# A change to a kernel

A Trainium2 kernel in raw Bass. Each change is traced through the code before it is run; then its result is given, and at the end why.

## The inputs

From the reference program:

~~~python
D_MODEL = 1024
BATCH = 1
SEQ = 256
DEPTH = 2
HEAD_DIM = 64
N_HEADS_A = 4
N_HEADS_B = 4
N_HEADS_C = 4
N_HEADS_D = 4
N_KV_D = 2
DIFF_DIM = HEAD_DIM // 2
IDX_HEADS = 8
IDX_DIM = 64
TOPK_MAX = 256
WINDOW = 128
BLOCK = 128
D_FF = 4 * D_MODEL
D_PLE = 256
ROPE_THETA = 10000.0
EPS = 1e-6
NEG_INF = -1e30
MIX_WIDTH = (N_HEADS_A + N_HEADS_B + N_HEADS_C + N_HEADS_D) * HEAD_DIM
SPLIT_WIDTHS = (
    N_HEADS_A * HEAD_DIM, N_HEADS_A * HEAD_DIM, N_HEADS_A * HEAD_DIM,
    IDX_HEADS * IDX_DIM, IDX_DIM, IDX_HEADS,
    N_HEADS_B * HEAD_DIM, N_HEADS_B * HEAD_DIM, N_HEADS_B * HEAD_DIM,
    N_HEADS_B,
    N_HEADS_C * HEAD_DIM, N_HEADS_C * HEAD_DIM, N_HEADS_C * HEAD_DIM,
    N_HEADS_D * HEAD_DIM, N_KV_D * HEAD_DIM, N_KV_D * HEAD_DIM,
)
D_IN = sum(SPLIT_WIDTHS)
D_MIX = D_MODEL
A_DIM = D_MIX // 4
A_GROUPS = 4
A_CHUNK = 128
B_HEAD_DIM = 128
B_DIM = D_MIX // 2
B_HEADS = B_DIM // B_HEAD_DIM
B_CONV = 4
B_CHUNK = 64
C_HEAD_DIM = 64
C_QBLOCK = 128
def setup_inputs(seed=0):
    out = dict(first_inputs(seed))
    for name, value in second_inputs(seed + 1).items():
        if name != "x":
            out[name + "_2"] = value
    return out
def setup_inputs(seed=0):
    import zlib
    import numpy as np
    out = dict(_drawn_inputs(seed))
    spreads = {}
    factors = {'lambda_q2': 3.304,
     'a_ln_g_2': 25.028,
     'a_ln_b_2': 28.665,
     'a_bs_2': 7.547,
     'b_norm_g_2': 14.982}
    for name, (base, spread) in spreads.items():
        noise = np.random.default_rng([zlib.crc32(name.encode()), seed]).standard_normal(out[name].shape)
        drawn = base * np.exp(spread * noise) if base else spread * noise
        out[name] = __import__('jax').numpy.asarray(drawn.astype(out[name].dtype))
    for name, factor in factors.items():
        out[name] = (out[name] * factor).astype(out[name].dtype)
    return out
~~~

## The kernel

This version passes the check below. Parts that the changes do not touch are left out, as marked.

~~~python
import math
from contextlib import ExitStack
import numpy as np
import concourse.bass as bass
from concourse import mybir
F32 = mybir.dt.float32
F32R = mybir.dt.float32r
I32 = mybir.dt.int32
U32 = mybir.dt.uint32
ALU = mybir.AluOpType
ACT = mybir.ActivationFunctionType
AX_X = mybir.AxisListType.X
P = 128
D = 1024
S = 256
NTB = S // P
KT = D // P
# ... lines 18 to 28 left out
D_Q, D_K, D_V, D_IN = 2892, 3148, 3276, 3404
# ... lines 30 to 32 left out
DK = 128
CHUNK = 64
LEVELS = 6
FF2 = 2816
FT2 = FF2 // P
CH2 = 256
NCH2 = FF2 // CH2
NE = 8
N_TAPS = DEPTH * 4 * 12
ALPHA = (2.0 * DEPTH) ** 0.25
R = 5
H = 4
LEAD = 4
SLOT = 2048
HALF = FF2 // 2
JT = HALF // P
UNITS_E = 6 * KT
assert JT * D == KT * HALF and 16 * HALF == (R + H) * SLOT + 2 * KT * S
CT_N = 2 * NE + 2
# ... lines 52 to 74 left out
    for tb in range(NTB):
# ... lines 76 to 104 left out
        self.sem, self.made, self.seen = sem, 0, {}
    def next(self, who, n=1):
        self.seen[who] = self.seen.get(who, 0) + n
        return self.seen[who]
def build(nc, at, n_const, const_d, w, out_d):
# ... lines 110 to 112 left out
    def sig(name):
        return Signal(ctx.enter_context(nc.semaphore(name)))
# ... lines 115 to 130 left out
    xTh, xTl = xT[:, 0], xT[:, 1]
    X = sb("X", [P, NTB, D])
    XN = sb("XN", [P, NTB, D])
    VEC = sb("VEC", [P, 2, D])
    ARENA_N = 17472
    arena_base = padded_to(LINE)
    ARENA = sb("ARENA", [P, ARENA_N])
# ... lines 138 to 144 left out
    POS = sb("POS", [P, NTB], I32)
    IDX = sb("IDX", [P, NTB, 8], U32)
    FLAG = sb("FLAG", [P, 2], I32)
# ... lines 148 to 150 left out
    G = ctx.enter_context(nc.psum_tensor("G", [P, 6, 512], F32))
    T = [G[:, 4 + i, :] for i in range(2)]
    Sp = ctx.enter_context(nc.psum_tensor("Sp", [P, 2, 512], F32))
# ... lines 154 to 156 left out
    ident = c("ident")
# ... lines 158 to 168 left out
    ssq, ms, rstd = small(2), small(2), small(2)
# ... lines 170 to 183 left out
    mv = small(4).rearrange("p (t n) -> p t n", t=2)
    def ar(o, n):
        assert o + n <= ARENA_N, (o, n)
        return ARENA[:, o:o + n]
    PROJ = ar(0, NTB * D_IN).rearrange("p (t n) -> p t n", t=NTB)
# ... lines 189 to 218 left out
    RSIN32 = ROT[:, 320:384].rearrange("p (t n) -> p t n", t=2)
    ANG = ar(0, 96).rearrange("p (t n) -> p t n", t=2)
# ... lines 221 to 226 stand in the diff
    HBT = XN[:, :, :].rearrange("p b (m s) -> p b m s", m=4)
    PLETh = parts_at("PLETh", arena_base, 64 * S, [P, 2, S])
    PLETl = parts_at("PLETl", arena_base, 66 * S, [P, 2, S])
    PLR = ar(0, NTB * D).rearrange("p (t n) -> p t n", t=NTB)
# ... lines 231 to 265 left out
    HS = ar(2 * FT2 * S, 2 * NTB * CH2).rearrange("p (b t n) -> p b t n", b=2, t=NTB)
    HB2 = ar(2 * FT2 * S + 1024, 2 * NTB * CH2).rearrange("p (b t n) -> p b t n", b=2, t=NTB)
# ... lines 268 to 274 left out
    ACC = ar(om + 512, NTB * D).rearrange("p (t n) -> p t n", t=NTB)
# ... lines 276 to 285 left out
    CW = ar(om + 4608 + 64, NTB * CT_N).rearrange("p (t e) -> p t e", t=NTB)
# ... lines 287 to 296 left out
    COUNTS, TOTALS = G[:, 2, 0:2 * NE], G[:, 5, 0:NE]
    x_loaded = [sig("x_loaded0"), sig("x_loaded1")]
# ... lines 299 to 304 stand in the diff
    misc_used = sig("misc_used")
    w_in_slot = [Signal(ctx.enter_context(nc.semaphore(f"w_in_slot{i}"))) for i in range(R)]
    w_hi, w_lo = sig("w_high_part"), sig("w_low_part")
    w_used = sig("w_used")
    g_half = sig("g_first_half")
    x_full = [sig("x_full0"), sig("x_full1")]
    x_hi = [sig("x_high0"), sig("x_high1")]
    x_taken = [sig("x_taken0"), sig("x_taken1")]
# ... lines 313 to 315 left out
    s_ssq, s_rstd, xn_ready = sig("ssq_ready"), sig("rstd_ready"), sig("xn_ready")
# ... lines 317 to 320 left out
    dstep, astep, pstep = sig("dve_step"), sig("act_step"), sig("pool_step")
# ... lines 322 to 338 left out
    silu_ready, hb_ready = sig("silu_ready"), sig("hidden_ready")
# ... lines 340 to 342 left out
    out_done = sig("out_written")
    m_flag, f_out, f_r, f_p = sig("overflow_flag"), sig("result_ready"), sig("final_dve"), sig("final_pool")
# ... lines 345 to 347 left out
    m_i, m_u, m_t, m_x = sig("e_token_of_slot"), sig("e_slots_known"), sig("e_token_of_slot_taken"), sig("e_token_rows")
    x_stored = sig("rows_of_x_stored")
# ... lines 350 to 355 stand in the diff
    n_use = {"pe": 0, "dve": 0, "act": 0}
    g_dve_in = [[], []]
    vec_free = []
    block = ctx.enter_context(nc.Block())
    def step(eng, ins, s):
        ins.then_inc(s.sem, 1)
        s.made += 1
        eng.wait_ge(s.sem, s.made)
    def uses_pieces(W, pieces):
        uses, c0 = [[], []], 0
        for n0, n1 in pieces:
# ... lines 367 to 384 left out
    assert sorted(x for ch in IN_CHUNKS for x in ch) == [(0, 512), (512, 768), (768, 1280), (1280, 1792), (1792, 2304), (2304, 2816), (2816, 3328), (3328, D_IN)]
# ... lines 386 to 390 left out
    TILES = []
# ... lines 392 to 396 left out
        for n0 in range(0, D_FF, 512):
# ... lines 398 to 409 left out
    def floats_of(use):
        return sum(m * D if c0 is None else 4 * m for _, c0, m in use)
    def slot_cols_of(buf, slot, width):
# ... lines 413 to 418 stand in the diff
            def load(dst, src):
                sp.dma_start(dst, src, allow_slow_non_contiguous=True).then_inc(loaded.sem, 16)
# ... lines 421 to 431 left out
            sp.dma_start(TAPS, w["conv_w_2"].rearrange("l j (b p) -> (l j b) p", p=P)).then_inc(rows_loaded.sem, 16)
# ... lines 433 to 442 stand in the diff
            if n >= R:
                sp.wait_ge(w_used.sem, n - R + 1)
            width = sum(x[2] for x in use)
            for src, c0, m in use:
                dst = slot_rows_of(ring, n % R, m) if c0 is None else slot_cols_of(ring, n % R, width)[:, :, c0:c0 + m]
                sp.dma_start(dst, src).then_inc(w_in_slot[n % R].sem, 16)
# ... lines 449 to 451 left out
        def expert(i, e):
            ds = bass.ds(e, 1)
            for j in range(UNITS_E):
                u, c0 = j % KT, HALF * (j // (2 * KT) % 2)
                sp.wait_ge(w_used.sem, i * UNITS_E + (U0 + j - KT + 1))
# ... lines 457 to 461 left out
                sp.dma_start(e_raw[:, u, :], src).then_inc(e_slot[u].sem, 16)
        sp.wait_ge(w_used.sem, U0)
        with sp.Fori(0, NE) as i:
            expert(i, i)
        sp.wait_ge(m_flag.sem, 1)
        over = sp.value_load(FLAG[0:1, 0:1], min_val=0, max_val=1)
        with sp.If(over > 0):
            with sp.Fori(NE, 2 * NE) as i:
# ... lines 470 to 476 stand in the diff
        if kind == "a":
# ... lines 478 to 523 left out
    def _(pe):
        n_t, n_x, n_p = [0, 0], [0, 0], [0, 0]
# ... lines 526 to 538 left out
        def weights_low(slots):
            pe.wait_ge(w_lo.sem, slots[2] + 1)
# ... lines 541 to 545 left out
        def product(out, ah, al, bh, bl, start, stop, **kw):
            pe.matmul(out, ah, bh, start=start, stop=False, **kw)
            pe.matmul(out, ah, bl, start=False, stop=False, **kw)
            return pe.matmul(out, al, bh, start=False, stop=stop, **kw)
# ... lines 550 to 555 left out
        def chunk_made(banks, by, times=1):
# ... lines 557 to 563 left out
        def transposes(i, pairs, parts=False, act_takes=False, other=False):
# ... lines 565 to 571 left out
            t_free[i] = (x_taken[i] if parts else p_taken if act_takes else t_taken[i], n[i])
            last.then_inc((x_full[i] if parts else p_full if act_takes else t_full[i]).sem, 1)
        def all_evacuated():
            for i in range(2):
                bank_free_t(i)
        def token_transposes(src, tb, ready):
# ... lines 578 to 588 stand in the diff
            bh, bl = slot_rows_of(ring_hi, slots[0], m), slot_rows_of(ring_lo, slots[1], m)
            toks = slice(tb * P, (tb + 1) * P)
            for q in groups:
                k, h = q // 2, q % 2
                cs = slice(h * 512, (h + 1) * 512)
                last = product(out[:, h, :], ah[:, k0 + k, toks], al[:, k0 + k, toks], bh[:, k, cs], bl[:, k, cs],
# ... lines 595 to 598 left out
        def lead(src, ready, part, banks_of, slots_per_half, tail, after_first=None, ahead=1):
            slots = []
# ... lines 601 to 626 left out
            for j in range(LEAD):
# ... lines 628 to 638 left out
                else:
                    last = part(slots[j], j, 1, range(4), product)
                last.then_inc(w_used.sem, 1)
        def first_cols(src, ready, widths, by, times=1, by2=None, ahead=1):
            lead(src, ready, lambda slots, j, tb, groups, product: cols_tile(slots, j % 2, tb, widths[j // 2], 2 * (j // 2) + tb, groups, product),
# ... lines 644 to 655 stand in the diff
            for tb in range(NTB):
                chunk_made([2 * tb, 2 * tb + 1], by)
        def product_rows(ah, al, n_tiles, by, behind, tail, rows_made=None):
            banks_free(range(4))
            for t in range(n_tiles - LEAD):
                if rows_made:
                    rows_made(t)
                slots = weights()
                for tb in range(NTB):
                    last = rows_tile(slots, 2, ah, al, 2 * t, 2 * n_tiles, tb, g_of(tb))
                last.then_inc(w_used.sem, 1)
# ... lines 667 to 669 left out
            slots = []
            for tb in range(NTB):
                for j in range(LEAD):
# ... lines 673 to 681 left out
                    if tb:
                        last.then_inc(w_used.sem, 1)
# ... lines 684 to 686 left out
        def product_tokens(src, ready, by, tail, after_first=None):
# ... lines 688 to 690 left out
        def turns(n, bank):
            for _ in range(n):
                pe.transpose(bank[:, 0:P], ident, ident)
        pe.wait_ge(c_loaded[0].sem, 16)
        for l in range(DEPTH):
            def xn_block(tb):
# ... lines 697 to 707 stand in the diff
                if isinstance(col, tuple):
                    return IKD[:, {A_IK: 0, D_K: 1, D_K + 64: 2}[col[1]], tb, :]
                return PROJ[:, tb, col:col + P]
            def head_transposes(i, first, n):
                transposes(i, [(T[i][:, k * S + tb * P:k * S + tb * P + P], head_source(first + k, tb)) for k in range(n) for tb in range(NTB)],
# ... lines 713 to 725 left out
            for i in range(2, 5):
                b = 2 * (i % 2)
                banks_free([b, b + 1])
                for j in range(2):
                    slots = weights()
                    for tb in range(NTB):
                        last = cols_tile(slots, j, tb, 512, b + tb)
                    last.then_inc(w_used.sem, 1)
# ... lines 734 to 759 left out
            def last_columns(j, tb):
                bank = Sp[:, j // 2, :] if tb else G[:, 2 - 2 * (j // 2), :]
                width = widths[j // 2]
                bh, bl = slot_cols_of(ring_hi, last_cols[j][0], width), slot_cols_of(ring_lo, last_cols[j][1], width)
                toks = slice(tb * P, (tb + 1) * P)
# ... lines 765 to 984 left out
        for l in range(DEPTH):
# ... lines 986 to 1163 left out
            if l == 0:
                def hidden2(ch):
                    pe.wait_ge(hb_ready.sem, hb_ready.next("pe"))
                    i = ch % 2
                    transposes(i, [(T[i][:, k * 256 + tb * P:k * 256 + tb * P + P], HB2[:, i, tb, k * P:(k + 1) * P])
                                   for k in range(2) for tb in range(NTB)], parts=True)
# ... lines 1170 to 1181 stand in the diff
            for k in ks:
                if low:
                    last = pe.matmul(ROUTE[:, tb, 0, :], xTl[:, k, toks], RWh[:, k, :], start=False, stop=k == KT - 1, skip_group_check=True)
                else:
                    last = pe.matmul(ROUTE[:, tb, :, :], xTh[:, k, toks], RWS[:, k, :], start=k == 0, stop=False, skip_group_check=True)
# ... lines 1187 to 1205 left out
        pe.wait_ge(x_hi[1].sem, n_x[1])
# ... lines 1207 to 1216 left out
        def gather_half(bank, half):
            g4 = G[:, bank, :].rearrange("p (k j) -> p k j", k=4)
            for k in range(4):
                cs = slice((4 * half + k) * P, (4 * half + k + 1) * P)
# ... lines 1221 to 1232 left out
        def scatter(tb):
            for h in range(2):
                cs = slice(h * 512, (h + 1) * 512)
# ... lines 1236 to 1311 left out
        n_all = pe.value_load(FLAG[0:1, 1:2], min_val=NE, max_val=2 * NE)
        pe.wait_ge(m_gd.sem, n_all + 1)
        for h in range(2):
            pe.wait_ge(z_l.sem, h + 1)
            cs = slice(h * 512, (h + 1) * 512)
# ... lines 1317 to 1322 left out
    def _(act):
        n_t, n_x = [0], [0, 0]
        slot_count = [0] * R
        n_hi = [0]
        def high_parts(upto):
            while n_hi[0] < min(upto, U0):
                n = n_hi[0]
                n_hi[0] += 1
                m = floats_of(TILES[n])
                slot_count[n % R] += 16 * len(TILES[n])
                act.wait_ge(w_in_slot[n % R].sem, slot_count[n % R])
                if n >= H:
                    act.wait_ge(w_used.sem, n - H + 1)
                nc.scalar.activation(ring_hi[:, n % H, 0:m], ring[:, n % R, 0:m], ACT.Copy).then_inc(w_hi.sem, 1)
        def met(n, ahead=H - 1):
            n_use["act"] += n
            high_parts(n_use["act"] + ahead)
        def full(n, ahead=H - 1):
# ... lines 1341 to 1345 left out
        def evac(dst):
            t1()
            n = dst.free_size()
            nc.scalar.activation(dst, T[1][:, 0:n].rearrange("p (k s) -> p k s", k=dst.shape[1]), ACT.Copy).then_inc(t_taken[1].sem, 1)
        def high_evac(i, dst, bank=None):
            n_x[i] += 1
            act.wait_ge(x_full[i].sem, n_x[i])
            nc.scalar.activation(dst, (T[i] if bank is None else bank)[:, :].rearrange("p (k s) -> p k s", k=dst.shape[1]), ACT.Copy).then_inc(x_hi[i].sem, 1)
        def high_evac_half(dst):
            high_evac(0, dst)
        def block_evac(tb):
            for i in range(2):
                high_evac(i, xTh[:, 4 * i:4 * i + 4, tb * P:(tb + 1) * P])
# ... lines 1359 to 1361 left out
        def mean_square(src, tb):
            nc.scalar.activation(XN[:, tb, :], src, ACT.Square, scale=D ** -0.5, accum_out=ssq[:, tb:tb + 1]).then_inc(s_ssq.sem, 1)
        def block_sum(tb):
            if tb == 0:
                act.wait_ge(g_half.sem, g_half.next("act"))
            else:
                act.wait_ge(w_used.sem, n_use["act"])
        def mean_square_of_product(tb, src=G):
# ... lines 1370 to 1385 left out
        def heads_evac(dst, bank=T[0]):
            act.wait_ge(p_full.sem, p_full.next("act"))
            n = dst.free_size()
            nc.scalar.activation(dst, bank[:, 0:n].rearrange("p (k s) -> p k s", k=dst.shape[1]), ACT.Copy).then_inc(p_taken.sem, 1)
        def exps(u):
# ... lines 1391 to 1394 left out
                nc.scalar.activation(esk[:, u % 2, :], esk[:, u % 2, :], ACT.Exp)
            for m in range(4):
# ... lines 1397 to 1419 stand in the diff
                act.wait_ge(idx_s.sem, idx_s.next("act"))
                if r:
# ... lines 1422 to 1434 left out
            for i in range(5):
# ... lines 1436 to 1439 left out
                if i == 4:
                    heads_evac(QKT[:, 0:2, :])
# ... lines 1442 to 1447 stand in the diff
                    act.wait_ge(d2a.sem, d2a.next("act"))
                    nc.scalar.activation(RWh, RW[:, :, :], ACT.Copy)
# ... lines 1450 to 1462 left out
            nc.scalar.activation(GL[:, :, :], GL[:, :, :], ACT.Ln, bias=c("one")).then_inc(a2d.sem, 1)
# ... lines 1464 to 1471 left out
            act.wait_ge(w_used.sem, n_use["act"] + 2)
            columns_taken(5, 1, Sp[:, 0, :])
            n_used = n_use["act"]
            for u in range(NU):
# ... lines 1476 to 1490 left out
                if u == 3:
                    act.wait_ge(w_used.sem, n_used + 4)
# ... lines 1493 to 1557 left out
        for l in range(DEPTH):
# ... lines 1559 to 1586 left out
            for q, i in enumerate(SEQ2):
                n0, n1 = IN2_CHUNKS[i]
# ... lines 1589 to 1607 left out
                if i == 5:
# ... lines 1609 to 1613 left out
                    nc.scalar.activation(GL[:, :, :], GL[:, :, :], ACT.Ln, bias=c("one")).then_inc(a2d.sem, 1)
# ... lines 1615 to 1642 left out
            nc.scalar.activation(WTs[:, :, :, :], Sp[:, :, :].rearrange("p c (i t) -> p c i t", i=8), ACT.Copy).then_inc(a2pe.sem, 1)
# ... lines 1644 to 1646 left out
            for tb in range(NTB):
                act.wait_ge(o_full.sem, o_full.next("act"))
                for h in range(H2):
                    last = nc.scalar.activation(SQ[:, (4 * tb + h) * P:(4 * tb + h + 1) * P], Sp[:, tb, h * P:(h + 1) * P], ACT.Square,
                                                scale=DK ** -0.5, accum_out=ms8[:, 4 * tb + h:4 * tb + h + 1])
# ... lines 1652 to 1660 left out
            if l == 0:
                met(0, LEAD)
                block_evac(1)
                for ch in range(NCH2 + 1):
                    if ch < NCH2:
                        full(2)
# ... lines 1667 to 1673 stand in the diff
                block_evac(0)
                met(0)
        block_evac(1)
        def first_tokens(half):
# ... lines 1678 to 1681 left out
            nc.scalar.activation(xgTh[:, 4 * half:4 * half + 4, :], G[:, 3 + half, :].rearrange("p (k j) -> p k j", k=4), ACT.Copy).then_inc(r_h.sem, 1)
        def gather_act(i):
            act.wait_ge(m_g.sem, i + 1)
            nc.scalar.activation(xgTh[:, :, :], G[:, 0:2, :].rearrange("p b (k j) -> p (b k) j", k=4), ACT.Copy).then_inc(m_ga.sem, 1)
        def result(n):
            act.wait_ge(w_used.sem, n * UNITS_E + U0)
            nc.scalar.activation(YBh[:, :], Sp[:, :, :].rearrange("p b n -> p (b n)"), ACT.Copy).then_inc(m_yh.sem, 1)
        def expert_act(i, first=False):
            def high_part(j):
                u = j % KT
                act.wait_ge(e_slot[u].sem, i * (16 * UNITS_E // KT) + 16 * (j // KT + 1))
                act.wait_ge(w_used.sem, i * UNITS_E + (U0 + j - KT + 1))
                nc.scalar.activation(e_hi[:, u, :], e_raw[:, u, :], ACT.Copy).then_inc(w_hi.sem, 1)
            def gates(hf):
                act.wait_ge(w_used.sem, i * UNITS_E + (U0 + (2 * hf + 1) * KT))
                nc.scalar.activation(HSe, G[:, 0:3, :].rearrange("p b n -> p (b n)")[:, 0:HALF], ACT.Silu).then_inc(m_silu.sem, 1)
            def hidden_e(hf):
                act.wait_ge(m_tf.sem, i * 2 + (hf + 1))
                src = G[:, 3:6, :].rearrange("p b (q t) -> p (b q) t", q=4)[:, 0:JT, :]
                nc.scalar.activation(hEh[:, hf * JT:(hf + 1) * JT, :], src, ACT.Copy).then_inc(m_th.sem, 1)
# ... lines 1702 to 1721 left out
        act.wait_ge(w_used.sem, U0)
# ... lines 1723 to 1729 left out
                expert_act(i)
        n_all = act.value_load(FLAG[0:1, 1:2], min_val=NE, max_val=2 * NE)
# ... lines 1732 to 1737 stand in the diff
    PI_C = float(np.float32(TWO_PI - PI_A - np.float64(np.float32(TWO_PI - PI_A))))
    PI_MAX = 3.1415925
    ROUND = 12582912.0
    @block.vector
    def _(dve):
        v = nc.vector
        n_t, n_x = [0], [0, 0]
        n_lo = [0]
        def do(ins, s=None):
            step(dve, ins, s or dstep)
        def low_parts(upto):
            while n_lo[0] < min(upto, U0):
                n = n_lo[0]
                n_lo[0] += 1
                dve.wait_ge(w_hi.sem, n + 1)
                cs = slice(0, floats_of(TILES[n]))
                v.tensor_tensor(ring_lo[:, n % R, cs], ring[:, n % R, cs], ring_hi[:, n % H, cs].bitcast(F32), ALU.subtract).then_inc(w_lo.sem, 1)
        def low_half(half):
            n = n_lo[0]
            cs = slice(half * SLOT // 2, (half + 1) * SLOT // 2)
# ... lines 1758 to 1763 left out
        def met(n, ahead=H - 1):
            n_use["dve"] += n
            low_parts(n_use["dve"] + ahead)
        def full(n, ahead=H - 1):
            met(n, ahead)
            dve.wait_ge(w_used.sem, n_use["dve"])
        def low_evac(i, dst, high, bank=None):
            n_x[i] += 1
            dve.wait_ge(x_hi[i].sem, n_x[i])
            v.tensor_tensor(dst, (T[i] if bank is None else bank)[:, :].rearrange("p (k s) -> p k s", k=dst.shape[1]), high.bitcast(F32), ALU.subtract).then_inc(x_taken[i].sem, 1)
        def block_sum(tb):
            if tb == 0:
                dve.wait_ge(g_half.sem, g_half.next("dve"))
            else:
                dve.wait_ge(w_used.sem, n_use["dve"])
# ... lines 1779 to 1785 left out
        def block_evac(tb):
            for i in range(2):
                ks, toks = slice(4 * i, 4 * i + 4), slice(tb * P, (tb + 1) * P)
                low_evac(i, xTl[:, ks, toks], xTh[:, ks, toks])
# ... lines 1790 to 1804 left out
        def g_tokens(tb, src=G):
            return src[:, 2 * tb:2 * tb + 2, :].rearrange("p b n -> p (b n)")
        def normed_product(tb, gain, src=G):
            dve.wait_ge(s_rstd.sem, s_rstd.next("dve"))
# ... lines 1809 to 1814 left out
        def pre_norm(tb, gain):
            dve.wait_ge(s_rstd.sem, s_rstd.next("dve"))
            by_halves(lambda cs: v.scalar_tensor_tensor(XN[:, tb, cs], X[:, tb, cs], rstd[:, tb:tb + 1], gain[:, cs], ALU.mult, ALU.mult), xn_ready)
        def normed_in(n, addend, gain, beside=None):
# ... lines 1819 to 1832 left out
            pre_norm(1, gain)
            met(0, 3)
# ... lines 1835 to 1840 stand in the diff
            for tb in range(NTB):
                do(v.tensor_scalar(ANG[:, tb, :], c("inv_freq"), posf[:, tb:tb + 1], None, ALU.mult))
            do(v.tensor_scalar(KK_, ANG, 1.0 / TWO_PI, ROUND, ALU.mult, ALU.add))
            do(v.tensor_scalar(KK_, KK_, ROUND, None, ALU.subtract))
# ... lines 1845 to 1863 left out
        def parameters():
# ... lines 1865 to 1867 left out
            for l in range(DEPTH):
                lam0 = 0.8 - 0.6 * math.exp(-0.3 * l)
                do(v.tensor_scalar(lamt[:, l:l + 1], lamt[:, l:l + 1], lam0, None, ALU.subtract))
                do(v.tensor_scalar(p_sub[:, l, :], p_sub[:, l, :], 1.0 - lam0, None, ALU.mult))
            do(v.tensor_scalar(p_sink, p_sink, -1.0, None, ALU.mult))
# ... lines 1873 to 1886 stand in the diff
                    do(rope(PROJ[:, tb, col:col + heads * 64], RCOS[:, tb, :], RSIN[:, tb, :], heads, 64, ROPE_A, ROPE_B), s if tb else None)
            def add_dots(r, s=None):
# ... lines 1889 to 1961 left out
            def out(u):
# ... lines 1963 to 1967 left out
                dst = XN[:, tb, o0:o0 + 64 * n].rearrange("p (m d) -> p m d", m=n)
# ... lines 1969 to 2081 left out
        def moments(src, tb, width, s_out):
            n = max(1, width // 512)
            wd_ = width // n
            for q in range(n):
                do(v.bn_stats(bst[:, tb, 6 * q:6 * q + 6], src[:, tb, q * wd_:(q + 1) * wd_]))
            do(v.bn_aggr(mv[:, tb, :], bst[:, tb, 0:6 * n]))
            do(v.tensor_scalar(mv[:, tb, 1:2], mv[:, tb, 1:2], 1e-5, None, ALU.add), s_out)
        def centred(src, tb, gain):
            do(v.scalar_tensor_tensor(src[:, tb, :], src[:, tb, :], mv[:, tb, 0:1], gain, ALU.subtract, ALU.mult))
        def post_norm(f_of, ready, dst, s, gains_no, s_out=d2p, s_back=p2d, between=None):
# ... lines 2092 to 2112 left out
        for l in range(DEPTH):
# ... lines 2114 to 2239 left out
            for lv in range(1, LEVELS):
# ... lines 2241 to 2252 left out
                if 2 <= lv <= NTB + 1:
# ... lines 2254 to 2256 left out
                    cs = slice(4 * tb, 4 * tb + 4)
# ... lines 2258 to 2276 left out
            def less_state(n):
                tb, half = n // 2, n % 2
                rows, cs = slice(half * CHUNK, (half + 1) * CHUNK), slice(4 * tb, 4 * tb + 4)
# ... lines 2280 to 2318 left out
            if l == 0:
                block_evac(1)
                met(0, LEAD)
                for ch in range(NCH2 + 1):
                    if ch < NCH2:
# ... lines 2324 to 2330 stand in the diff
                met(FT2 // 2, 0)
                post_norm(g_tokens, block_sum, X, d2pe, 2 * DEPTH + 2 * l + 2)
# ... lines 2333 to 2350 left out
        def slots(i):
# ... lines 2352 to 2354 left out
        def tokens_low():
            v.tensor_tensor(xgTl[:, :, :], G[:, 0:2, :].rearrange("p b (k j) -> p (b k) j", k=4), xgTh[:, :, :].bitcast(F32), ALU.subtract).then_inc(m_gd.sem, 1)
# ... lines 2357 to 2378 left out
        def first_tokens(half):
            dve.wait_ge(r_h.sem, half + 1)
            hs = slice(4 * half, 4 * half + 4)
            v.tensor_tensor(xgTl[:, hs, :], G[:, 3 + half, :].rearrange("p (k j) -> p k j", k=4), xgTh[:, hs, :].bitcast(F32),
                            ALU.subtract).then_inc(m_gd.sem if half else r_l.sem, 1)
# ... lines 2384 to 2392 left out
        def expert_dve(i, first=False):
# ... lines 2394 to 2403 left out
            def hidden_e(hf):
                dve.wait_ge(m_th.sem, i * 2 + (hf + 1))
                src = G[:, 3:6, :].rearrange("p b (q t) -> p (b q) t", q=4)[:, 0:JT, :]
                ks = slice(hf * JT, (hf + 1) * JT)
                v.tensor_tensor(hEl[:, ks, :], src, hEh[:, ks, :].bitcast(F32), ALU.subtract).then_inc(m_tt.sem, 1)
# ... lines 2409 to 2451 left out
        n_all = dve.value_load(FLAG[0:1, 1:2], min_val=NE, max_val=2 * NE)
        dve.wait_ge(m_acc.sem, n_all * 2 + 1)
        for tb in range(NTB):
            do(v.scalar_tensor_tensor(ACC[:, tb, :], X[:, tb, :], ALPHA, ACC[:, tb, :], ALU.mult, ALU.add))
        for h in range(2):
            cs = slice(h * 512, (h + 1) * 512)
            dve.wait_ge(z_h.sem, h + 1)
# ... lines 2459 to 2477 stand in the diff
    @block.gpsimd
    def _(pool):
        g = nc.gpsimd
        def load(dst, src, s=loaded):
            pool.dma_start(dst, src, allow_slow_non_contiguous=True).then_inc(s.sem, 16)
        def power(dst, src, n, s):
            g.tensor_tensor(dst, src, c("mhalf")[:, 0:n], ALU.pow).then_inc(s.sem, 1)
# ... lines 2485 to 2487 left out
        def rms():
            for tb in range(NTB):
                pool.wait_ge(s_ssq.sem, s_ssq.next("pool"))
                root(tb, ssq[:, tb:tb + 1], EPS, s_rstd)
        def rms_behind_rms():
            for tb in range(NTB):
                for _ in range(2):
                    pool.wait_ge(s_ssq.sem, s_ssq.next("pool"))
                    root(tb, ssq[:, tb:tb + 1], EPS, s_rstd)
        def layer_norm(s_in=d2p, s_out=p2d, between=None):
            for tb in range(NTB):
                pool.wait_ge(s_in.sem, s_in.next("pool"))
                power(rstd[:, tb:tb + 1], mv[:, tb, 1:2], 1, s_out)
                if between and tb == 0:
                    between()
        def asked(dst, src, n, s_in=d2p, s_out=p2d):
            pool.wait_ge(s_in.sem, s_in.next("pool"))
            power(dst, src, n, s_out)
        def rope(x, cos, sin, heads, width, a, b, s=None):
# ... lines 2507 to 2510 left out
            step(pool, g.tensor_tensor(b[:, :, 0:hw], xv[:, :, hw:], sin[:, 0:hw].unsqueeze(1).to_broadcast([P, heads, hw]), ALU.mult), pstep)
            step(pool, g.tensor_tensor(b[:, :, hw:], xv[:, :, 0:hw], sin[:, hw:].unsqueeze(1).to_broadcast([P, heads, hw]), ALU.mult), pstep)
            step(pool, g.tensor_tensor(xv, a, b, ALU.add), s or pstep)
        def gains(q, name, l):
            vec_loaded[q].made += 16
# ... lines 2516 to 2525 stand in the diff
                gains_loaded(1)
                rms()
                gains(0, "norm_post_mix", l)
            def rotated(col, heads, width, tb, s=None):
                cos, sin = (RCOS32, RSIN32) if width == 32 else (RCOS, RSIN)
# ... lines 2531 to 2562 left out
        for l in range(DEPTH):
# ... lines 2564 to 2570 left out
            for tb in range(NTB):
                pool.wait_ge(o_ms.sem, o_ms.next("pool"))
                cs = slice(4 * tb, 4 * tb + 4)
# ... lines 2574 to 2584 left out
            if l == DEPTH - 1:
                for tb in range(NTB):
                    pool.dma_start(rows_d[tb * P:(tb + 1) * P, :], X[:, tb, :]).then_inc(x_stored.sem, 16)
# ... lines 2588 to 2593 left out
        def expert_pool(i):
            pool.wait_ge(m_t.sem, i + 1)
            pool.wait_ge(m_g.sem, i + 1)
            g.indirect_dma_start(XG, None, rows_d, bass.IndirectOffsetOnAxis(ROWS[:, 0:1], 0)).then_inc(m_x.sem, 16)
# ... lines 2598 to 2600 left out
        pool.wait_ge(m_flag.sem, 1)
        over = pool.value_load(FLAG[0:1, 0:1], min_val=0, max_val=1)
# ... lines 2603 to 2609 stand in the diff
        "w_ple_proj", "w_ple_gate", "w_in_2", "conv_w_2", "a_ln_g_2", "a_ln_b_2", "a_ws_2", "a_bs_2", "b_a_log_2",
        "b_dt_bias_2", "b_norm_g_2", "w_out_2", "ln1_g_2", "ln1_b_2", "ln2_g_2", "ln2_b_2", "ffn_w_gate_2", "ffn_w_up_2",
        "ffn_w_down_2", "moe_router_2", "moe_w_gate_2", "moe_w_up_2", "moe_w_down_2"]
def kernel(**inputs):
# ... lines 2614 to 2624 left out
    out_d = nc.dram_tensor("out", (1, S, D), F32, kind="ExternalOutput").ap()
# ... lines 2626 to 2628 left out
~~~

## The check

Each version is built for the chip and then run in the instruction-level simulator with its race detector on. The run must end, and the outputs must be finite and agree with the reference within bounds. A version can fail by a data race, a semaphore race, a deadlock, NaN or inf, wrong values, a read of memory that it has not written, or a refusal by the build. The simulator fills memory that was never written with NaN and refuses most reads of bytes that still belong to an earlier tile. The race detector takes semaphore waits and drains, with what follows from them, as order. Queue order serves between TensorE's matmuls and transposes, except in the row-tile case below; on another engine it does not order a compute instruction's write after an earlier compute instruction's read, whatever the distance. It also counts as data races, when nothing orders them, two engines on one PSUM bank and 32-partition quadrant, reads included; two matmuls from different row tiles of one tiling mode into one bank and quadrant; and two Pool instructions in which different Q7 cores both read or both write the same 16 partitions, the cores being counted from each operand's start partition. A wait on an engine's compute instruction covers its earlier compute instructions. Most reads of SBUF or PSUM bytes last written under another tensor's name are refused, padding included.

## Change 1, to the kernel above

~~~diff
--- before.py
+++ after.py
@@ -221,6 +221,8 @@
     KK_ = ar(96, 96).rearrange("p (t n) -> p t n", t=2)
     SN = ar(192, 96).rearrange("p (t n) -> p t n", t=2)
     SH = ar(288, 96).rearrange("p (t n) -> p t n", t=2)
+    GAIN8, GAIN_T = ar(o - 4608, P)[0:KT, :], ar(o - 4096, KT)
+    JUNK = ar(o - 3584, NTB * D).rearrange("p (t n) -> p t n", t=NTB)
     hTh = parts_at("hTh", arena_base, 0, [P, 32, S])
     hTl = parts_at("hTl", arena_base, 32 * S, [P, 32, S])
     HB = XN[:, :, :].rearrange("p b (t n) -> p b t n", t=NTB)
@@ -299,6 +301,8 @@
     c_loaded = [sig("first_tables_loaded"), sig("tables_loaded")]
     pos_loaded = sig("positions_loaded")
     rows_loaded = sig("rows_loaded")
+    gain_loaded, gain_turned = sig("gain_rows_loaded"), sig("gain_column_made")
+    x_scaled = [sig("tokens_times_gain0"), sig("tokens_times_gain1")]
     loaded = sig("params_loaded")
     vec_loaded = [sig("vec_loaded0"), sig("vec_loaded1")]
     misc_loaded = sig("misc_loaded")
@@ -350,6 +354,7 @@
     m_p, m_g, m_gd, m_ga = sig("e_slots"), sig("e_gathered"), sig("e_gather_taken_dve"), sig("e_gather_taken_act")
     m_yh, m_y = sig("e_y_high_part"), sig("e_y_taken")
     m_sc, m_acc = [sig("e_scattered0"), sig("e_scattered1")], sig("tables_cleared_then_e_added")
+    f_sum, f_mean, f_sq = sig("final_sum"), sig("final_mean"), sig("final_squares")
     r_ms, r_root = sig("router_norm_moments"), sig("router_norm_roots")
     z_h, z_l, z_s = sig("last_y_high_part"), sig("last_y_low_part"), sig("last_scattered")
     r_g, r_h, r_l = sig("first_gather_half"), sig("first_tokens_high"), sig("first_tokens_low")
@@ -413,6 +418,8 @@
         return buf[:, slot, 0:4 * width].rearrange("p (k n) -> p k n", k=4)
     def slot_rows_of(buf, slot, n):
         return buf[:, slot, 0:n * D].rearrange("p (k n) -> p k n", k=n)
+    def scaled_of(tb, i):
+        return XN[:, tb, i * 512:(i + 1) * 512].rearrange("p (k s) -> p k s", k=4)
     @block.sync
     def _(sp):
         def small_parameters():
@@ -433,10 +440,12 @@
             sp.dma_start(ABS, w["a_bs_2"].rearrange("l g t -> (l g) t")).then_inc(rows_loaded.sem, 16)
         c1 = at["nm"][0]
         sp.dma_start(C[:, 0:c1], const_d[:, 0:c1]).then_inc(c_loaded[0].sem, 16)
-        sp.dma_start(POS[:, :], w["positions"][0].rearrange("(t p) -> p t", p=P), allow_slow_non_contiguous=True).then_inc(pos_loaded.sem, 16)
-        for tb in range(NTB):
-            sp.dma_start(X[:, tb, :], w["x"][0, tb * P:(tb + 1) * P, :]).then_inc(x_loaded[tb].sem, 16)
+        sp.dma_start(GAIN8, w["norm_pre_mix"][0].rearrange("(k p) -> k p", p=P)).then_inc(gain_loaded.sem, 16)
+        sp.dma_start(X[:, 0, :], w["x"][0, 0:P, :]).then_inc(x_loaded[0].sem, 16)
         for n, use in enumerate(TILES):
+            if n == LEAD:
+                sp.dma_start(X[:, 1, :], w["x"][0, P:S, :]).then_inc(x_loaded[1].sem, 16)
+                sp.dma_start(POS[:, :], w["positions"][0].rearrange("(t p) -> p t", p=P), allow_slow_non_contiguous=True).then_inc(pos_loaded.sem, 16)
             if n == R:
                 small_parameters()
                 sp.dma_start(C[:, c1:], const_d[:, c1:]).then_inc(c_loaded[1].sem, 16)
@@ -470,7 +479,7 @@
                 expert(i, i - NE)
         for q, (tb, cs) in enumerate([(0, slice(0, D)), (1, slice(0, D // 2)), (1, slice(D // 2, D))]):
             sp.wait_ge(f_out.sem, q + 1)
-            sp.dma_start(out_d[0, tb * P:(tb + 1) * P, cs], ACC[:, tb, cs]).then_inc(out_done.sem, 16)
+            sp.dma_start(out_d[0, tb * P:(tb + 1) * P, cs], XN[:, tb, cs]).then_inc(out_done.sem, 16)
         sp.wait_ge(out_done.sem, 16 * 3)
     ORDER = [0, 2, 1, 3]
     def maps(kind, j=0):
@@ -578,11 +587,11 @@
             for i in range(2):
                 ready(tb)
                 transposes(i, [(T[i][:, k * P:(k + 1) * P], src[:, tb, (4 * i + k) * P:(4 * i + k + 1) * P]) for k in range(4)], parts=True)
-        def cols_tile(slots, j, tb, width, bank, groups=range(4), product=product):
+        def cols_tile(slots, j, tb, width, bank, groups=range(4), product=product, dst=G):
             bh, bl = slot_cols_of(ring_hi, slots[0], width), slot_cols_of(ring_lo, slots[1], width)
             toks = slice(tb * P, (tb + 1) * P)
             for k in groups:
-                last = product(G[:, bank, 0:width], xTh[:, 4 * j + k, toks], xTl[:, 4 * j + k, toks], bh[:, k, :], bl[:, k, :],
+                last = product(dst[:, bank, 0:width], xTh[:, 4 * j + k, toks], xTl[:, 4 * j + k, toks], bh[:, k, :], bl[:, k, :],
                                j == 0 and k == 0, j == 1 and k == 3)
             return last
         def rows_tile(slots, m, ah, al, k0, n, tb, out, groups=range(4), product=product):
@@ -644,12 +653,12 @@
                  lambda j, tb: [2 * (j // 2) + tb], 1, None, None, ahead)
             for q in range(2):
                 chunk_made([2 * q, 2 * q + 1], by2 if q and by2 else by, times)
-        def chunk_cols(width, banks, by):
+        def chunk_cols(width, banks, by, dst=G):
             banks_free(banks)
             for j in range(2):
                 slots = weights()
                 for tb in range(NTB):
-                    last = cols_tile(slots, j, tb, width, banks[tb])
+                    last = cols_tile(slots, j, tb, width, banks[tb], dst=dst)
                 last.then_inc(w_used.sem, 1)
             chunk_made(banks, by)
         def tokens_made(by):
@@ -697,11 +706,17 @@
                 pe.wait_ge(xn_ready.sem, xn_ready.next("pe"))
             def x_block(tb):
                 pe.wait_ge(d2pe.sem, d2pe.next("pe"))
+            def x_raw(tb):
+                pe.wait_ge(x_loaded[tb].sem, 16)
             if l == 0:
-                turns(30, G[:, 3, :])
-                token_transposes(XN, 0, xn_block)
-                turns(10, G[:, 3, :])
-            first_cols(XN, xn_block, [512, 512], ("act",), NTB, ahead=2)
+                pe.wait_ge(gain_loaded.sem, 16)
+                pe.transpose(G[:, 1, 0:KT], GAIN8, ident[0:KT, 0:KT]).then_inc(gain_turned.sem, 1)
+                turns(6, G[:, 3, :])
+                token_transposes(X, 0, x_raw)
+                turns(14, G[:, 3, :])
+                first_cols(X, x_raw, [512, 512], ("act",), NTB, ahead=2)
+            else:
+                first_cols(XN, xn_block, [512, 512], ("act",), NTB, ahead=2)
             sp2 = Sp[:, :, :].rearrange("p b n -> p (b n)")
             def head_source(q, tb):
                 col = QK_COLS[q]
@@ -1170,12 +1185,11 @@
                 for ch in range(NCH2):
                     b = 2 * (ch % 2)
                     if ch > 1:
-                        chunk_cols(512, [b, b + 1], ())
+                        chunk_cols(512, [b, b + 1], (), Sp if ch == NCH2 - 1 else G)
                     elif ch == 0:
                         first_cols(X, x_block, [512, 512], ())
                     if ch:
                         hidden2(ch - 1)
-                pe.wait_ge(hb_ready.sem, hb_ready.seen["pe"] + 1)
                 product_rows(hT2h, hT2l, FT2 // 2, ("dve",), (lambda: hidden2(NCH2 - 1),), lambda: token_transposes(X, 0, x_block))
         def route(tb, ks, low):
             toks = slice(tb * P, (tb + 1) * P)
@@ -1397,23 +1411,28 @@
                 last = nc.scalar.activation(PROBS[:, u % 2, m, 0:nk], g_map(u, nk)[:, m, :], ACT.Exp, scale=SCALE[kind],
                                             bias=nmx[:, u % 2, m:m + 1], accum_out=rsum[:, u % 2, m:m + 1])
             last.then_inc(probs.sem, 1)
+        def scaled_evac(tb):
+            for i in range(2):
+                n_x[i] += 1
+                act.wait_ge(x_scaled[i].sem, n_x[i])
+                nc.scalar.activation(xTh[:, 4 * i:4 * i + 4, tb * P:(tb + 1) * P], scaled_of(tb, i), ACT.Copy).then_inc(x_hi[i].sem, 1)
+        def first_square(tb):
+            act.wait_ge(x_loaded[tb].sem, 16)
+            nc.scalar.activation(JUNK[:, tb, :], X[:, tb, :], ACT.Square, scale=D ** -0.5, accum_out=ssq[:, tb:tb + 1]).then_inc(s_ssq.sem, 1)
         for l in range(DEPTH):
             if l == 0:
-                for tb in range(NTB):
-                    act.wait_ge(x_loaded[tb].sem, 16)
-                    mean_square(X[:, tb, :], tb)
-                high_evac(0, xTh[:, 0:4, 0:P])
-                high_parts(1)
-                high_evac(1, xTh[:, 4:8, 0:P])
+                scaled_evac(0)
                 high_parts(LEAD)
-                block_evac(1)
+                first_square(0)
+                scaled_evac(1)
+                first_square(1)
                 act.wait_ge(d2a.sem, d2a.next("act"))
                 nc.scalar.activation(SN[:, :, :], KK_[:, :, :], ACT.Sin)
                 nc.scalar.activation(SH[:, :, :], KK_[:, :, :], ACT.Sin, scale=0.5).then_inc(a2d.sem, 1)
             def columns_taken(i, tb, src):
                 c0 = 0
                 for n0, n1 in IN_CHUNKS[i]:
-                    last = nc.scalar.activation(PROJ[:, tb, n0:n1], src[:, c0:c0 + n1 - n0], ACT.Copy)
+                    last = nc.scalar.activation(PROJ[:, tb, n0:n1], src[:, c0:c0 + n1 - n0], ACT.Copy, scale=1.0 if l else rstd[:, tb:tb + 1])
                     c0 += n1 - n0
                 last.then_inc(g_act.sem, 1)
             def dots_taken(r):
@@ -1442,6 +1461,8 @@
                     evac(QKT[:, 2:4, :])
                     dots_taken(1)
                 full(1)
+                if i == 0 and l == 0:
+                    act.wait_ge(s_rstd.sem, NTB)
                 for tb in range(NTB):
                     columns_taken(i, tb, G[:, 2 * (i % 2) + tb, :])
                 if i == 2 and l == 0:
@@ -1667,7 +1688,7 @@
                         if ch >= 2:
                             act.wait_ge(hb_ready.sem, 2 * DEPTH + ch - 1)
                         b = 2 * (ch % 2)
-                        nc.scalar.activation(HS[:, ch % 2, :, :], G[:, b:b + 2, 0:CH2], ACT.Silu).then_inc(silu_ready.sem, 1)
+                        nc.scalar.activation(HS[:, ch % 2, :, :], (Sp if ch == NCH2 - 1 else G[:, b:b + 2, :])[:, :, 0:CH2], ACT.Silu).then_inc(silu_ready.sem, 1)
                     if ch:
                         high_evac((ch - 1) % 2, hT2h[:, 2 * ch - 2:2 * ch, :])
                 met(FT2 // 2, 1)
@@ -1732,6 +1753,11 @@
         act.wait_ge(w_used.sem, n_all * UNITS_E + U0)
         for h in range(2):
             nc.scalar.activation(YBh[:, h * 512:(h + 1) * 512], Sp[:, h, :], ACT.Copy).then_inc(z_h.sem, 1)
+        for tb in range(NTB):
+            act.wait_ge(f_sum.sem, tb + 1)
+            nc.scalar.activation(ar(2 * FT2 * S + tb * HALF, D), ACC[:, tb, :], ACT.Identity, scale=-1.0 / D, accum_out=mv[:, tb, 0:1]).then_inc(f_mean.sem, 1)
+            act.wait_ge(f_mean.sem, tb + 1)
+            nc.scalar.activation(ar(2 * FT2 * S + tb * HALF, D), ACC[:, tb, :], ACT.Square, bias=mv[:, tb, 0:1], accum_out=mv[:, tb, 1:2]).then_inc(f_sq.sem, 1)
     TWO_PI = 2 * math.pi
     PI_A = float(np.float32(6.28125))
     PI_B = float(np.float32(TWO_PI - PI_A))
@@ -1835,6 +1861,16 @@
             block_evac(1)
             met(0, 4)
         dve.wait_ge(c_loaded[0].sem, 16)
+        def gained(tb):
+            for i in range(2):
+                dve.wait_ge(x_full[i].sem, n_x[i] + 1)
+                v.tensor_tensor(scaled_of(tb, i), T[i][:, :].rearrange("p (k s) -> p k s", k=4),
+                                GAIN_T[:, 4 * i:4 * i + 4].unsqueeze(2).to_broadcast([P, 4, P]), ALU.mult).then_inc(x_scaled[i].sem, 1)
+            for i in range(2):
+                ks, toks = slice(4 * i, 4 * i + 4), slice(tb * P, (tb + 1) * P)
+                n_x[i] += 1
+                dve.wait_ge(x_hi[i].sem, n_x[i])
+                v.tensor_tensor(xTl[:, ks, toks], scaled_of(tb, i), xTh[:, ks, toks].bitcast(F32), ALU.subtract).then_inc(x_taken[i].sem, 1)
         def angles():
             dve.wait_ge(pos_loaded.sem, 16)
             do(v.tensor_copy(posf, POS[:, :]))
@@ -1873,14 +1909,14 @@
         for l in range(DEPTH):
             lsl = slice(4 * l, 4 * l + 4)
             if l == 0:
+                dve.wait_ge(gain_turned.sem, 1)
+                v.tensor_copy(GAIN_T, G[:, 1, 0:KT])
+                gained(0)
+                s_rstd.next("dve", NTB)
+                low_parts(LEAD - 1)
+                gained(1)
+                low_parts(LEAD)
                 angles()
-                pre_norm(0, VEC[:, 1, :])
-                low_evac(0, xTl[:, 0:4, 0:P], xTh[:, 0:4, 0:P])
-                pre_norm(1, VEC[:, 1, :])
-                low_evac(1, xTl[:, 4:8, 0:P], xTh[:, 4:8, 0:P])
-                low_parts(LEAD - 1)
-                block_evac(1)
-                low_parts(LEAD)
                 rotations()
             def rotate(col, heads, s=None):
                 for tb in range(NTB):
@@ -2324,7 +2360,7 @@
                         met(2)
                         dve.wait_ge(silu_ready.sem, silu_ready.next("dve"))
                         b = 2 * (ch % 2)
-                        do(v.tensor_tensor(HB2[:, ch % 2, :, :], HS[:, ch % 2, :, :], G[:, b:b + 2, CH2:2 * CH2], ALU.mult), hb_ready)
+                        do(v.tensor_tensor(HB2[:, ch % 2, :, :], HS[:, ch % 2, :, :], (Sp if ch == NCH2 - 1 else G[:, b:b + 2, :])[:, :, CH2:2 * CH2], ALU.mult), hb_ready)
                     if ch:
                         ks = slice(2 * ch - 2, 2 * ch)
                         low_evac((ch - 1) % 2, hT2l[:, ks, :], hT2h[:, ks, :])
@@ -2459,19 +2495,21 @@
             v.tensor_tensor(YBl[:, cs], Sp[:, h, :], YBh[:, cs].bitcast(F32), ALU.subtract).then_inc(z_l.sem, 1)
         def added(tb):
             dve.wait_ge(z_s.sem, tb + 1)
-            do(v.scalar_tensor_tensor(ACC[:, tb, :], G[:, 2 * tb:2 * tb + 2, :].rearrange("p b n -> p (b n)"), CW[:, tb, bass.ds(n_all, 1)], ACC[:, tb, :],
-                                      ALU.mult, ALU.add))
+            v.scalar_tensor_tensor(ACC[:, tb, :], G[:, 2 * tb:2 * tb + 2, :].rearrange("p b n -> p (b n)"), CW[:, tb, bass.ds(n_all, 1)], ACC[:, tb, :],
+                                   ALU.mult, ALU.add).then_inc(f_sum.sem, 1)
+        def centred_out(tb):
+            dve.wait_ge(f_mean.sem, tb + 1)
+            do(v.scalar_tensor_tensor(XN[:, tb, :], ACC[:, tb, :], mv[:, tb, 0:1], VEC[:, 0, :], ALU.add, ALU.mult))
         def finished(tb, cs):
-            v.scalar_tensor_tensor(ACC[:, tb, cs], ACC[:, tb, cs], rstd[:, tb:tb + 1], VEC[:, 1, cs], ALU.mult, ALU.add).then_inc(f_out.sem, 1)
+            v.scalar_tensor_tensor(XN[:, tb, cs], XN[:, tb, cs], rstd[:, tb:tb + 1], VEC[:, 1, cs], ALU.mult, ALU.add).then_inc(f_out.sem, 1)
         added(0)
-        moments(ACC, 0, D, f_r)
         added(1)
+        dve.wait_ge(f_sum.sem, NTB)
         dve.wait_ge(vec_loaded[0].sem, 16 * 4 * DEPTH)
-        centred(ACC, 0, VEC[:, 0, :])
-        moments(ACC, 1, D, f_r)
+        centred_out(0)
         dve.wait_ge(f_p.sem, 1)
         finished(0, slice(0, D))
-        centred(ACC, 1, VEC[:, 0, :])
+        centred_out(1)
         dve.wait_ge(f_p.sem, 2)
         for h in range(2):
             finished(1, slice(h * 512, (h + 1) * 512))
@@ -2516,10 +2554,9 @@
             pool.dma_start(VEC[:, q, :], w[name][l].partition_broadcast(P)).then_inc(vec_loaded[q].sem, 16)
         def gains_loaded(q):
             pool.wait_ge(vec_loaded[q].sem, vec_loaded[q].made)
-        gains(1, "norm_pre_mix", 0)
         pool.wait_ge(c_loaded[0].sem, 16)
-        gains_loaded(1)
         rms()
+        pool.wait_ge(w_used.sem, LEAD)
         gains(0, "norm_post_mix", 0)
         for l in range(DEPTH):
             if l:
@@ -2603,7 +2640,10 @@
         with pool.If(over > 0):
             for i in range(NE, 2 * NE):
                 expert_pool(i)
-        layer_norm(f_r, f_p)
+        for tb in range(NTB):
+            pool.wait_ge(f_sq.sem, tb + 1)
+            step(pool, g.tensor_scalar(ms[:, tb:tb + 1], mv[:, tb, 1:2], 1.0 / D, 1e-5, ALU.mult, ALU.add), pstep)
+            power(rstd[:, tb:tb + 1], ms[:, tb:tb + 1], 1, f_p)
     ctx.close()
 _INS = ["x", "p", "positions", "w_in", "b_forget", "lambda_q1", "lambda_k1", "lambda_q2", "lambda_k2", "diff_subln",
         "sinks", "w_out", "norm_pre_mix", "norm_post_mix", "norm_pre_mlp", "norm_post_mlp", "w_mlp_up", "w_mlp_down",
~~~

### Trace

1. The hunks in order:
- `GAIN8`, `GAIN_T`, `JUNK` become ARENA views at `o-4608`, `o-4096`, `o-3584`.
- New semaphores `gain_loaded`, `gain_turned`, `x_scaled[2]`, `f_sum`, `f_mean`, `f_sq`; `scaled_of` views half of `XN[:, tb]`.
- SP loads GAIN8, then X block 0; X block 1 and POS come at n == LEAD. The output is stored from XN, not ACC.
- `cols_tile` and `chunk_cols` get `dst`.
- PE turns GAIN8 into G bank 1 and transposes raw X. FFN chunk 10 goes to Sp, and one `hb_ready` wait goes.
- ACT gets `scaled_evac`, `first_square`, an rstd scale in `columns_taken`, Silu from Sp, and the final sums.
- DVE gets the GAIN_T copy, `gained`, the product from Sp, and a new ending. Pool drops one gain load and waits on `w_used`; its ending changes.

2. Arena views. GAIN8 is [8,128] at o-4608..o-4480, GAIN_T is 8 floats at o-4096, and JUNK is 2048 floats at o-3584..o-1536. They are mutually disjoint. The line that sets `o` is left out, so overlap with another early view cannot be formed.

3. Gain path on PE. SP fills GAIN8 with +16 and PE does `pe.wait_ge(gain_loaded.sem, 16)`. The ident table is covered by `c_loaded[0]`. `pe.transpose(G[:, 1, 0:KT], GAIN8, ident[0:KT, 0:KT])` takes [8,128] to [128,8], all fp32. The operands are legal. The turns write bank 3 and the token transposes write T, that is banks 4 and 5, so bank 1 is left to DVE's read.

4. Could `first_cols` overwrite bank 1 while DVE copies from it? Bank 1 is j=0 and j=1, tb=1 of `2 * (j // 2) + tb`. PE must take the low parts of block 1 first, which follow DVE's `x_taken` increments. Those come after the copy in DVE's stream, and a wait on an engine's compute instruction covers its earlier compute ones. The wait inside `lead` is in a left-out part, but `t_free[i]` also names `x_taken`. The printed lines raise no fault here.

5. Gain path on DVE. The stream at l = 0 is:
`dve.wait_ge(gain_turned.sem, 1)`;
`v.tensor_copy(GAIN_T, G[:, 1, 0:KT])`, with no `then_inc` and no wait on itself;
then in `gained(0)`, i=0: `dve.wait_ge(x_full[0].sem, 1)` and a `tensor_tensor` whose second input is `GAIN_T[:, 0:4]` broadcast.
Does anything order this read after the write? The only wait between is on `x_full[0]`. PE raises it after the X transposes, which need `x_loaded[0]`, `gain_loaded` and ident, and nothing from DVE. So its arrival says nothing of the copy. `n_x[0]` is 0, so the value waited for is 1, made by PE's block 0 alone.

6. Might DVE's in-order queue serve instead? The Trainium skill's VectorE page says that the DRAIN does not make a same-engine read-after-write safe without a semaphore, with stale operands measured between consecutive ops. It also reports that one intervening DVE op removed the staleness, but here the first multiply is the very next DVE instruction. The wait does not count as an engine op. The detector takes only semaphore waits and drains as order outside TensorE. The ordinary helper `do` increments and waits `dstep`; this copy does not use it. The write of GAIN_T and its first read are therefore unordered on every schedule.

7. The i=1 multiply reads `GAIN_T[:, 4:8]`, two instructions behind the copy, after `x_full[1]`, again a PE increment. It is also unordered. The first wait that follows from the copy is `x_hi[0]`: ACT raises it after `x_scaled[0]`, which DVE raised later than the copy. So `gained(1)` is ordered, but only `gained(1)`.

8. The rest of `gained`: scaled XN is written and `x_scaled[i]` incremented. ACT waits 1, reads, writes xTh and raises `x_hi[i]`. DVE waits `x_hi[i]` at 1 and subtracts. The chain runs through ACT, so DVE's reread of its own XN is ordered. Block 1 uses values 2 and other bytes of XN. T is now read by DVE only, and `x_taken` is raised after those reads, so PE's reuse of T is covered.

9. Deadlock at the start? PE transposes block 0; DVE scales, ACT takes the high part, DVE the low. ACT then makes four high parts, DVE three low ones, and block 1 repeats the cycle. `high_parts(LEAD)` waits for `w_used` only at n >= H = 4, and n ends at 3. SP reaches X block 1 at n=4 with no `w_used` wait, since R = 5. Pool's rms needs only `ssq`, then `w_used` at LEAD. No cycle appears.

10. Scale by rstd. `act.wait_ge(s_rstd.sem, NTB)` precedes the first columns: Pool makes 2. `s_rstd.next("dve", NTB)` keeps DVE's count. Scaling the columns after the product equals norming the rows before it, with the gain already applied to the transposed tokens. The values agree. JUNK and X are separate outputs and inputs; `c_loaded[0]` still precedes Pool's pow.

11. FFN chunk 10: b = 2 * (10 % 2) = 0, and `dst=Sp` takes banks 0 and 1. ACT reads Sp after `full(2)`, then DVE after `silu_ready`, so the two reads are ordered. Is the removed wait needed for G? `product_rows` writes G banks 0-3. Their last chunks are 8 (banks 0,1) and 9 (banks 2,3). `hidden2(9)` waits for chunk 9's `hb_ready`, whose DVE product follows Silu. G is free. `hidden2(10)` stays in `behind`. Earlier Sp readers are the mixer's, long behind waits on their consumers' products.

12. `vec_loaded[1]` loses one load of 16. The printed `gains_loaded` waits on `.made`, which follows. The final wait is on `vec_loaded[0]`, whose loads are unchanged. Absolute waits on `vec_loaded[1]` in left-out lines cannot be checked.

13. Ending. `added(0)` and `added(1)` raise `f_sum`; ACT waits tb+1, sums ACC times -1/D into `mv[:, tb, 0]`, waits for its own `f_mean`, then squares with that bias. The scratch rows step 1408 floats with width 1024, so they are disjoint. Pool computes sum/D + 1e-5, waits through `step`, takes the -0.5 power and raises `f_p`. DVE waits `f_sum` 2 and `f_mean`, writes XN through `do`, and `finished` waits `f_p`. SP stores XN after `f_out`. Here each same-engine dependence has its wait, unlike step 5.

14. One fault is certain from the printed lines: DVE's write of GAIN_T and the next DVE instruction's read of it have no semaphore or drain between them. It is met near the start, before any output. The ending, the Sp chunk and the start order give no competing failure. The forecast is a data race on GAIN_T; what remains for a pass is a detector that accepts VectorE queue order for a read after a write.

Verdict before the run: it fails with a data race (chance of passing: 10 in 100).

### Result

The version failed with a data race.

~~~text
RaceCondition: Single-core race (core 0)
READ(ARENA) without proper synchronization with prior op WRITE(ARENA) which is DVE instruction #1, but this READ is only synchronized with DVE instructions through #0.
Prior Instruction I-12926 : DVE TensorCopy wait:S[gain_column_made]>=1 out=[dt.float32@ARENA_set+13208:[[17472, 128], [1, 8]]] in=[dt.float32@G_set+512:[[3072, 128], [1, 8]]] 
Current Instruction I-12928 : DVE TensorTensor wait:S[x_full0]>=1 out=[dt.float32@XN_set:[[2048, 128], [1, 512]]] in=[dt.float32@G_set+2048:[[3072, 128], [1, 512]], dt.float32@ARENA_set+13208:[[17472, 128], [1, 4], [0, 128]]] op=AluOpType.mult  update:S[tokens_times_gain0]++1
~~~

## Trying a fix

Steps 5 and 6 already found this fault. I-12926 is the copy into GAIN_T, DVE instruction #1; I-12928 is the first multiply in `gained(0)`, synchronized only through #0. Its wait on x_full0 cannot cover the copy, so a completion wait is needed.

~~~diff
--- before.py
+++ after.py
@@ -1911,5 +1911,5 @@
             if l == 0:
                 dve.wait_ge(gain_turned.sem, 1)
-                v.tensor_copy(GAIN_T, G[:, 1, 0:KT])
+                do(v.tensor_copy(GAIN_T, G[:, 1, 0:KT]))
                 gained(0)
                 s_rstd.next("dve", NTB)
~~~

`do` adds one to `dstep` and waits for that count, so both multiplies of `gained(0)` follow the completed copy. Each printed use of `dstep` goes through the counting helper, and the copy depends only on `gain_turned`, so no cycle appears. The new ending has its own waits. The main risk is a second fault that the early stop hid: an arena overlap, or the order of the Sp chunk in left-out lines. Chance of passing: 83 in 100.

The patched version passed the check.

The run confirms that a completion wait on the copy closes the only fault the check met; the patched version was not run on a chip. The patch cures it and adds just that order. It gives up only the freedom of DVE to go on to its next wait before the copy completes. No other printed place shows the same slip. The other hunks were not tested alone.

## Why change 1 failed

The deciding rule is the check's: outside TensorE only waits and drains, with what follows from them, give order. Before the change no GAIN_T existed: `pre_norm` read the gain from `VEC[:, 1, :]`, behind an `s_rstd` wait that Pool met after `gains_loaded(1)`.

On a chip the hazard is genuine in kind. PE's six turns and four transposes would likely hide it, though nothing guarantees that. Not run.

The trace in hindsight. Steps 5 and 6 decided it, and the message bears them out. Steps 2, 4 and 12 rested on left-out lines. The message puts `GAIN_T` at 13208, so `o` is 17304 and `JUNK` ends at 15768, inside the 17472 floats. The passing run of the patched version settles for the check the doubts about early ARENA overlap, bank 1, absolute `vec_loaded[1]` waits, the Sp chunk and the new ending. The trace named no second fault, and the run showed none.

To carry over. When an instruction outside TensorE reads what its own engine wrote earlier, look between the two for a drain or for a wait that follows from the write itself. A wait on another engine's semaphore does not order the two if the increment that it counts does not follow from the write.
